# A change to a kernel

A Trainium2 kernel in raw Bass. Each change is traced through the code before it is run; then its result is given, and at the end why.

## The inputs

From the reference program:

~~~python
D_MODEL = 1024
BATCH = 1
SEQ = 256
DEPTH = 2
N_A_LAYERS = DEPTH // 2
N_B_LAYERS = DEPTH - N_A_LAYERS
N_DENSE = (DEPTH + 1) // 2
N_MOE = DEPTH // 2
RMS_EPS = 1e-6
A_HEADS = 4
A_INNER = D_MODEL
A_HEAD_DIM = A_INNER // A_HEADS
A_CONV = 4
A_CHUNK = 64
B_HEADS = 16
B_HEAD_DIM = D_MODEL // B_HEADS
B_KV_GROUPS = 4
B_REP = B_HEADS // B_KV_GROUPS
CMP_LEN = 32
CMP_STRIDE = 16
CMP_HIDDEN = 256
SEL_BLOCK = 64
SEL_TOPN = 16
WINDOW = 512
NSA_Q_BLOCK = 32
FORCED_SCORE = 1e4
FFN_DENSE = 2816
N_EXPERTS = 8
TOP_K = 2
FFN_EXPERT = 3584
FFN_TOKEN_BLOCK = 128
kernel_name = "yoco_mlstm_nsa_moe_block"
_drawn_inputs = setup_inputs
def setup_inputs(seed: int = 0) -> dict:
    key = jax.random.key(seed)
    ks = jax.random.split(key, 24)
    f32 = jnp.float32
    def nrm(k, shape, s):
        return jax.random.normal(k, shape, f32) * s
    D = D_MODEL
    HD = B_HEADS * B_HEAD_DIM
    GD = B_KV_GROUPS * B_HEAD_DIM
    i_bias = nrm(ks[4], (N_A_LAYERS, A_HEADS), 0.1)
    f_bias = jnp.linspace(3.0, 6.0, A_HEADS, dtype=f32)[None, :] + nrm(ks[5], (N_A_LAYERS, A_HEADS), 0.1)
    return {
        "x": nrm(ks[0], (BATCH, SEQ, D), 1.0),
        "norm_mix": 1.0 + nrm(ks[1], (DEPTH, D), 0.02),
        "norm_ffn": 1.0 + nrm(ks[2], (DEPTH, D), 0.02),
        "a_w_in": nrm(ks[3], (N_A_LAYERS, D, 4 * A_INNER + 2 * A_HEADS), D ** -0.5),
        "a_b_gate": jnp.concatenate([i_bias, f_bias], axis=-1),
        "a_conv": nrm(ks[6], (N_A_LAYERS, A_CONV, 2 * A_INNER), A_CONV ** -0.5),
        "a_norm_h": 1.0 + nrm(ks[7], (N_A_LAYERS, A_INNER), 0.02),
        "a_w_out": nrm(ks[8], (N_A_LAYERS, A_INNER, D), A_INNER ** -0.5),
        "norm_kv": 1.0 + nrm(ks[9], (D,), 0.02),
        "b_w_kv": nrm(ks[10], (D, 6 * GD), D ** -0.5),
        "b_cmp_pos": nrm(ks[11], (CMP_LEN, 2, B_HEAD_DIM), 0.02),
        "b_cmp_w1": nrm(ks[12], (2, CMP_LEN * B_HEAD_DIM, CMP_HIDDEN), (CMP_LEN * B_HEAD_DIM) ** -0.5),
        "b_cmp_w2": nrm(ks[13], (2, CMP_HIDDEN, B_HEAD_DIM), CMP_HIDDEN ** -0.5),
        "b_w_q": nrm(ks[14], (N_B_LAYERS, D, HD + 3 * B_HEADS), D ** -0.5),
        "b_b_gate": nrm(ks[15], (N_B_LAYERS, 3 * B_HEADS), 0.02),
        "b_w_out": nrm(ks[16], (N_B_LAYERS, HD, D), HD ** -0.5),
        "f_w_gu": nrm(ks[17], (N_DENSE, D, 2 * FFN_DENSE), D ** -0.5),
        "f_w_down": nrm(ks[18], (N_DENSE, FFN_DENSE, D), FFN_DENSE ** -0.5),
        "m_router": nrm(ks[19], (N_MOE, D, N_EXPERTS), D ** -0.5),
        "m_w_gu": nrm(ks[20], (N_MOE, N_EXPERTS, D, 2 * FFN_EXPERT), D ** -0.5),
        "m_w_down": nrm(ks[21], (N_MOE, N_EXPERTS, FFN_EXPERT, D), FFN_EXPERT ** -0.5),
        "norm_final": 1.0 + nrm(ks[22], (D,), 0.02),
    }
def setup_inputs(seed=0):
    import zlib
    import numpy as np
    out = dict(_drawn_inputs(seed))
    spreads = {}
    factors = {'norm_kv': 2.724, 'b_cmp_pos': 3.321, 'b_b_gate': 5.025, 'norm_final': 2.824}
    for name, (base, spread) in spreads.items():
        noise = np.random.default_rng([zlib.crc32(name.encode()), seed]).standard_normal(out[name].shape)
        drawn = base * np.exp(spread * noise) if base else spread * noise
        out[name] = __import__('jax').numpy.asarray(drawn.astype(out[name].dtype))
    for name, factor in factors.items():
        out[name] = (out[name] * factor).astype(out[name].dtype)
    return out
~~~

## The kernel

This version passes the check below. Parts that the changes do not touch are left out, as marked.

~~~python
import concourse.bass as bass
from concourse import mybir
from contextlib import ExitStack
P = 128
D, T = 1024, 256
NT, KD = T // P, D // P
HA, DA = 4, 256
HB, DB, G, R = 16, 64, 4, 4
NC_, CL, CS = 15, 32, 16
CH = 256
FD, NE, FE = 2816, 8, 3584
# ... lines 12 to 20 stand in the diff
UP_SLOTS, DOWN_SLOTS = 28, 14
JOB_SLOTS = UP_SLOTS + DOWN_SLOTS
PAIRS, PAIRS_MAX = NE // 2, NE // 2 + 4
CAP_B = 64
COLS = 2 * PAIRS_MAX + 2
XW = 2 * 16 * G * NC_ + 12
# ... lines 27 to 33 stand in the diff
C_BIF = C_CONV + 64
C_BG = C_BIF + 2
C_POS = C_BG + 48
# ... lines 37 to 40 left out
def trunk(nc, x, packed, wts, moe, norm_ffn1, norm_final, out):
# ... lines 42 to 46 left out
    def sb(name, shape, dt=F32, at=None):
        size = 4
        for n in shape[1:]:
            size *= n
        if at is None:
            at = edge[0]
            edge[0] = (at + size + 31) // 32 * 32
        return nc.alloc_sbuf_tensor_at(name, list(shape), dt, offset=at), at
    raw, raw_at = sb("raw", [P, RAW, SLOT])
    w_hi, _ = sb("w_hi", [P, SPLIT, SLOT], FR)
    w_lo, _ = sb("w_lo", [P, RAW, SLOT], FR, raw_at)
    xs, _ = sb("xs", [P, NT, D])
    xn, xn_at = sb("xn", [P, NT, D])
    ht_hi, ht_at = sb("ht_hi", [P, KD, T], FR)
    ht_lo, _ = sb("ht_lo", [P, KD, T], FR)
    at_hi, a0 = sb("at_hi", [P, 22 * T], FR)
    at_lo, _ = sb("at_lo", [P, 22 * T], FR)
    arena_end = edge[0]
    pk, pk_at = sb("pk", [P, C_END])
    ws_hi, _ = sb("ws_hi", [P, KD, WS + NE], FR)
    ws_lo, _ = sb("ws_lo", [P, KD, WS], FR)
    sg, sg_at = sb("sg", [P, NT, 512])
    av, _ = sb("av", [P, NT, 512])
    ident, ident_at = sb("ident", [P, P])
    tri_mask, _ = sb("tri_mask", [P, T])
    small, small_at = sb("small", [P, 512])
    sel_oh, _ = sb("sel_oh", [P, NT, P])
    slot_iota, _ = sb("slot_iota", [P, P])
    rows, _ = sb("rows", [4, 8, T], F32, sg_at)
    o = a0
    qk, _ = sb("qk", [P, 16, T], F32, o); o += 16 * T * 4
    va, _ = sb("va", [P, NT, HA, DA + 1], F32, o); o += NT * HA * (DA + 1) * 4
    og, _ = sb("og", [P, NT, D], F32, o); o += NT * D * 4
    wd, _ = sb("wd", [P, HA, 384], F32, o); o += HA * 384 * 4
    pd, _ = sb("pd", [P, 2, 384], F32, o); o += 2 * 384 * 4
    nsel, _ = sb("nsel", [4, HA, P], F32, o); o += HA * P * 4
    assert o <= arena_end
    o = a0
    kt, _ = sb("kt", [P, 2, G, T], F32, o); o += 2 * G * T * 4
    vv, _ = sb("vv", [P, NT, 2, G * DB], F32, o); o += NT * 2 * G * DB * 4
    qt, _ = sb("qt", [P, 8, T], F32, o); o += 8 * T * 4
    ct_at = o
    ct, _ = sb("ct", [P, 2, G, T], F32, o); o += 2 * G * T * 4
    xf_at = o
    xf, _ = sb("xf", [P, XW], F32, o); o += (XW * 4 + 31) // 32 * 32
    hidt, _ = sb("hidt", [P, 2, 2, G * NC_], F32, o); o += 4 * G * NC_ * 4
    vbd, _ = sb("vbd", [P, G, R * DB], F32, o); o += G * R * DB * 4
    dat, _ = sb("dat", [P, NT, T], F32, o); o += NT * T * 4
    att, _ = sb("att", [P, 2, 2, 32], F32, o); o += 128 * 4
    gat, _ = sb("gat", [P, NT, 48], F32, o); o += 96 * 4
# ... lines 97 to 106 stand in the diff
    pct, _ = sb("pct", [P, NT, 512], F32, xn_at)
    rows_b, _ = sb("rows_b", [P, 512], F32, xn_at)
    y_hi, _ = sb("y_hi", [P, D], FR, xn_at)
    y_lo, _ = sb("y_lo", [P, D], FR, xn_at + D * 4)
    y_b, _ = sb("y_b", [P, 512], F32, xn_at)
    g1b, _ = sb("g1b", [P, D], F32, sg_at)
    gfb, _ = sb("gfb", [P, D], F32, ht_at)
    dcb, dcb_at = sb("dcb", [P, NT, HB, NC_])
    cval, _ = sb("cval", [P, NT, NC_])
    q_scale, _ = sb("q_scale", [P, HB // 2])
    slope_row, _ = sb("slope_row", [P, HB], F32, dcb_at + 128)
    ones, _ = sb("ones", [P, P])
    tri1, _ = sb("tri1", [P, P])
    tri8, _ = sb("tri8", [P, NE, NE])
    hk_hi, hk_at = sb("hk_hi", [P, KD, T], FR)
    hk_lo, _ = sb("hk_lo", [P, KD, T], FR)
    more_at = (hk_at, pk_at - SLOT * 4)
    assert KD * T * 4 == SLOT * 4 and pk_at - SLOT * 4 == a0 + 22 * T * 4 + 28 * P * 4 and pk_at + SLOT * 4 <= sg_at
    more = [sb(f"more{i}", [P, 2, SLOT], F32, at)[0] for i, at in enumerate(more_at)]
    more_lo = [sb(f"more_lo{i}", [P, 2, SLOT], FR, at)[0] for i, at in enumerate(more_at)]
    at_b, _ = sb("at_b", [P, 28, CAP_B])
    selt, _ = sb("selt", [P, 2, 2 * P], FR, sg_at + 512 * 4)
    gcol, _ = sb("gcol", [P, 2])
    xb, _ = sb("xb", [P, KD, CAP_B], F32, ht_at + 4 * T * 4)
    iot, _ = sb("iot", [P, NE])
    tab, _ = sb("tab", [1, 32], I32)
    posj, _ = sb("posj", [P, NT, COLS])
    gatej, _ = sb("gatej", [P, NT, COLS])
    consts, _ = sb("consts", [P, 4])
    stats, _ = sb("stats", [P, 64])
    cmx, _ = sb("cmx", [P, 2, HB])
    kc, _ = sb("kc", [P, G, 48])
    big8, _ = sb("big8", [P, 2, NT * NE * NE], F32, dcb_at)
    lgt, _ = sb("lgt", [P, NT, P], F32, dcb_at)
    rt, _ = sb("rt", [P, 16, NT * NE])
    picks, _ = sb("picks", [P, 12, NE], F32, dcb_at)
    pwork, _ = sb("pwork", [P, NT, 8, NE], F32, dcb_at + 12 * NE * 4)
    sgb, _ = sb("sgb", [P, 2, 256], F32, ht_at + KD * T * 4 + 4 * T * 4)
    avb, _ = sb("avb", [P, 2, 256], F32, ht_at + KD * T * 4 + 6 * T * 4)
    assert edge[0] <= nc.sbuf_usable_end, edge[0]
    B = [ctx.enter_context(nc.psum_tensor(f"bank{i}", [P, 512], F32)) for i in range(8)]
    def sem(name):
        return ctx.enter_context(nc.semaphore(name))
# ... lines 150 to 160 left out
    s_y, s_xu = sem("y_ready"), sem("x_updated")
# ... lines 162 to 175 left out
    s_w2, s_kc = sem("compressed"), sem("compressed_copied")
    s_qc = sem("q_copied")
    s_ng, s_ngb, s_nge = sem("nsa_gates"), sem("nsa_gates_biased"), sem("nsa_gates_exp")
# ... lines 179 to 187 stand in the diff
    s_selm, s_rank, s_tab = sem("chosen"), sem("ranked"), sem("jobs_ready")
    s_sel, s_gs, s_sgc = sem("one_hot"), sem("places"), sem("places_copied")
    s_gt = sem("gathered_transposed")
# ... lines 191 to 197 left out
    FF0, DN0, KV0, W10, VV0, BO0, N0 = 20, 42, 53, 59, 65, 67, 71
# ... lines 199 to 241 left out
    for n in range(N_TABLE):
        b = buffer(n)
        before = newest.get(b)
# ... lines 245 to 254 left out
        step = load_count[n + 3 * ROUND] - load_count[n + 2 * ROUND]
# ... lines 256 to 269 left out
    def weights(buf, n, b):
        at = w_hi[:, hi_order(n) % SPLIT, :] if buf is w_hi else slot_raw(n) if buf is raw else slot_lo(n)
        return at.rearrange("p (a b) -> p a b", b=b)
    def head(n):
        return n // HB, n % HB
    def slope(h):
        return float(2.0 ** (-8.0 * (h + 1) / HB))
    def pair_banks(p):
        return (B[0], B[1]) if p % 2 else (B[2], B[3])
    def turn_bank(item):
        return B[4 + TURN_RING.index(item) % 2]
    def copied_turns(item):
# ... lines 282 to 292 stand in the diff
        return (B[4], B[5]) if h == HA - 1 else (B[6], B[7])
    def tile_ready(engine, sem_, c, t, n):
        if t == 0:
            engine.wait_ge(sem_, c + 1)
        else:
            engine.wait_ge(s_used, n + 1)
# ... lines 299 to 306 left out
    block = ctx.enter_context(nc.Block())
# ... lines 308 to 365 left out
    def _(pool):
        n = [0]
        g = nc.gpsimd
        def step(ins):
            n[0] += 1
            ins.then_inc(s_pc, 1)
            pool.wait_ge(s_pc, n[0])
        step(g.memset(ident[:], 0.0))
        step(g.affine_select(out=ident[:], in_=ident[:], compare_op=ALU.not_equal, fill=1.0, base=0,
                             pattern=[[-1, P]], channel_multiplier=1))
# ... lines 376 to 380 left out
        step(g.affine_select(out=nsel[:], in_=nsel[:], compare_op=ALU.not_equal, fill=-1.0, base=0,
                             pattern=[[-1, HA], [0, P]], channel_multiplier=1))
        step(g.memset(tri_mask[:], 0.0))
        step(g.affine_select(out=tri_mask[:, 0:P], in_=tri_mask[:, 0:P], compare_op=ALU.is_ge, fill=NEG,
                             base=0, pattern=[[1, P]], channel_multiplier=-1))
# ... lines 386 to 413 left out
        step(g.affine_select(out=tri1[:], in_=tri1[:], compare_op=ALU.is_gt, fill=0.0, base=0,
                             pattern=[[1, P]], channel_multiplier=-1))
        step(g.memset(tri8[:], 1.0))
        step(g.affine_select(out=tri8[:], in_=tri8[:], compare_op=ALU.is_gt, fill=0.0, base=0,
                             pattern=[[1, NE], [-1, NE]], channel_multiplier=0))
# ... lines 419 to 424 left out
        pool.wait_ge(s_xu, 8)
        for t in range(NT):
            step(g.iota(dat[:, t, :], [[-1, T]], base=t * P, channel_multiplier=1, allow_small_or_imprecise_dtypes=True))
            step(g.affine_select(out=dat[:, t, :], in_=dat[:, t, :], compare_op=ALU.is_ge, fill=-NEG,
                                 base=t * P, pattern=[[-1, T]], channel_multiplier=1))
        step(g.memset(xf[:, XW - 12:XW], 0.0))
        step(g.memset(kc[:], 0.0))
# ... lines 432 to 437 stand in the diff
        step(g.tensor_tensor(stats[:, 13:14], stats[:, 13:14], stats[:, 20:21], ALU.add))
        norm_tile(3, 1)
# ... lines 440 to 447 left out
    def _(act):
        a = nc.scalar.activation
        done = [0]
        def split_to(m):
            while done[0] <= min(m, N0 - 1 + TURN):
                n = done[0]
                if is_split(n):
                    act.wait_ge(landed[lander(n)], landing(0, n))
                    if n >= SPLIT:
                        act.wait_ge(s_used, hi_free(n))
                    a(w_hi[:, hi_order(n) % SPLIT, :], slot_raw(n), ACT.Copy).then_inc(s_hi, 1)
                done[0] += 1
        def square(i, t, updates=None, dst=xn):
            if updates is not None:
                act.wait_ge(s_xu, updates + 2 * (t + 1))
            else:
                act.wait_ge(s_x[t], 16)
            a(dst[:, t, :], xs[:, t, :], ACT.Square, accum_out=stats[:, 4 * i + t:4 * i + t + 1]).then_inc(s_sq, 1)
# ... lines 466 to 468 left out
        def tile_high(t, gain, base, banks, pairs=range(4)):
            for b in pairs:
                act.wait_ge(s_xt, base + 4 * t + b + 1)
                for k in (2 * b, 2 * b + 1):
                    ins = a(ht_hi[:, k, t * P:(t + 1) * P], B[banks[b]][:, (k % 2) * P:(k % 2 + 1) * P], ACT.Copy,
                            scale=pk[:, C_GAIN + 8 * gain + k:C_GAIN + 8 * gain + k + 1])
                ins.then_inc(s_hth, 1)
        def ht_high(p, gain, base, dst=ht_hi, banks=(0, 1, 2, 3)):
# ... lines 477 to 487 left out
        a(ws_hi[:, :, 0:WS], pk[:, C_WS:C_END].rearrange("p (k n) -> p k n", k=KD), ACT.Copy).then_inc(s_wshi, 1)
# ... lines 489 to 493 left out
        def em_rows():
# ... lines 495 to 497 left out
            a(small[:, 16:32], B[5][:, 0:16], ACT.Copy).then_inc(s_colc, 1)
# ... lines 499 to 515 left out
        for c in range(2):
            split_to(V0 + 2 * c + 1 + AHEAD)
            for t in range(NT):
                tile_ready(act, s_v, c, t, V0 + 2 * c + 1)
                a(va[:, t, 2 * c:2 * c + 2, 0:DA], B[2 + t - 2 * c][:, :].rearrange("p (h d) -> p h d", h=2),
                  ACT.Copy).then_inc(s_vc, 1)
# ... lines 522 to 555 left out
        def act_high(bank, dst, n):
            act.wait_ge(s_tp, n)
            a(dst, bank, ACT.Copy).then_inc(s_tph, 1)
# ... lines 559 to 579 left out
        for i in range(4):
# ... lines 581 to 584 left out
            if i < 2:
                a(ct[0:64, i, 0::2, :], lower, ACT.Copy).then_inc(s_kva, 1)
                a(ct[64:128, i, 0::2, 0:T - 1], lower[:, :, 1:T], ACT.Copy).then_inc(s_kva, 1)
            else:
                a(kt[0:64, i - 2, 0::2, :], lower, ACT.Copy).then_inc(s_kva, 1)
                a(kt[64:128, i - 2, 0::2, :], lower, ACT.Copy).then_inc(s_kva, 1)
# ... lines 591 to 602 left out
        a(sc[0:WS, 2, 0:T], B[2][0:WS, 0:T], ACT.Copy).then_inc(s_sfc, 1)
        q_copied(2)
        act.wait_ge(s_hidt, 1)
        a(hidt[:].rearrange("p c h n -> p h c n"),
          B[4][:, 0:2 * P].rearrange("p (h c n) -> p h c n", h=2, c=2)[:, :, :, 0:G * NC_], ACT.Copy).then_inc(s_hidc, 1)
        act.wait_ge(s_ngb, 2)
        a(gat[:].rearrange("p t n -> p (t n)"), gat[:].rearrange("p t n -> p (t n)"), ACT.Exp, scale=-1.0).then_inc(s_nge, 1)
        q_copied(3)
        act.wait_ge(s_w2, 1)
        for odd in range(2):
            rows_ = slice(64 * odd, 64 * odd + 64)
            a(kc[rows_, :, 32 * odd:32 * odd + NC_], B[5][rows_, 0:G * NC_].rearrange("p (g n) -> p g n", g=G),
              ACT.Copy).then_inc(s_kc, 1)
        split_to(BO0)
        def v_copied(t):
# ... lines 618 to 621 left out
            a(vv[:, t, :, :], B[7][:, :].rearrange("p (b d) -> p b d", b=2), ACT.Copy).then_inc(s_vvc, 1)
        def cmp_exp(t):
            act.wait_ge(s_cb, t + 1)
            a(pc[:, :, 0:NC_], pc[:, :, 0:NC_], ACT.Exp).then_inc(s_ce, 1)
        def cmp_copied(t):
            act.wait_ge(s_at, copied_turns(("c", t)))
            a(pct[:, t, :], turn_bank(("c", t))[:, :], ACT.Copy).then_inc(s_atc, 1)
        def head_exp(n):
# ... lines 630 to 695 stand in the diff
        split_to(N0 - 1 + TURN)
        def gathered_high(h, bank, a_job):
            act.wait_ge(s_gt, a_job * 2 + (h + 1))
            a(ht_hi[:, 2 * h:2 * h + 2, :].rearrange("p k (o t) -> p (k o) t", o=2),
              bank[:, :].rearrange("p (k t) -> p k t", k=4), ACT.Copy).then_inc(s_gah, 1)
        def rows_b_copied(bank, b_job):
            act.wait_ge(s_gab, b_job + 1)
            a(rows_b[:], bank[:, :], ACT.Copy).then_inc(s_grb, 1)
        def gathered_b(bank, b_job):
            act.wait_ge(s_gtb, b_job + 1)
            a(xb[:].rearrange("p (o k) t -> p o k t", o=2), bank[:, :].rearrange("p (k o t) -> p o k t", k=4, o=2),
              ACT.Copy).then_inc(s_gb, 1)
        def places_copied(job, k):
            act.wait_ge(s_gs, job + 1)
            a(gcol[:, k:k + 1], B[6][:, 2 * P:2 * P + 1], ACT.Copy).then_inc(s_gc, 1)
            a(selt[:, k, :], B[6][:, 0:2 * P], ACT.Copy).then_inc(s_sgc, 1)
# ... lines 712 to 714 left out
        def phase(i, first, up, up_plus, down, gather, gather_job):
# ... lines 716 to 718 left out
            def split(m):
                while nxt[0] <= min(m, length - 1 + (TURN if gather is not None else 0)):
                    n = first + nxt[0]
                    if is_split(n):
                        act.wait_ge(landed[lander(n)], landing(i, n))
                        act.wait_ge(s_used, hi_freed(i, n))
                        a(w_hi[:, hi_order(n) % SPLIT, :], slot_raw(n), ACT.Copy).then_inc(s_hi, 1)
                    nxt[0] += 1
            def used(m):
                act.wait_ge(s_used, i * (2 * JOB_SLOTS) + (first + m + 1))
            def high_a(c, plus):
                act.wait_ge(s_tp, (i + plus) * 7 + (11 + c + 1))
                a(at_hi[:, 4 * c * P:(4 * c + 4) * P], B[4 + c % 2][:, :], ACT.Copy).then_inc(s_tph, 1)
# ... lines 732 to 735 left out
            def turned_b(c):
                act.wait_ge(s_bt, i * 7 + (c + 1))
                src = B[4 + c % 2][:, 0:256].rearrange("p (b o t) -> p o b t", b=2, o=2)
                a(at_b[:, 4 * c:4 * c + 4, :].rearrange("p (o b) t -> p o b t", o=2), src, ACT.Copy).then_inc(s_bat, 1)
            for m in range(DOWN_SLOTS):
# ... lines 741 to 745 left out
                last = up_slot(c, h, 1, paired)
# ... lines 747 to 772 left out
            if down is not None:
                act.wait_ge(s_gc, i * 2 + (down + 1))
                if down == 0:
                    for h in range(2):
# ... lines 777 to 780 left out
                        a(y_hi[:, h * 512:(h + 1) * 512], B[2 + h][:, :], ACT.Copy, scale=gcol[:, 0:1]).then_inc(s_yh, 1)
                else:
                    used(length - 1)
                    a(y_b[:], B[0 if up is None else 2][:, :], ACT.Copy, scale=gcol[:, 1:2]).then_inc(s_yb, 1)
# ... lines 785 to 798 left out
        for n in range(4):
            t, half = divmod(n, 2)
            w = slice(half * 512, half * 512 + 512)
            act.wait_ge(s_xu, rounds * 8 + (17 + n))
# ... lines 803 to 805 left out
    def _(dve):
        v = nc.vector
        done, ch = [0], [0]
        def split_to(m):
            while done[0] <= min(m, N0 - 1 + TURN):
                n = done[0]
                if is_split(n):
                    dve.wait_ge(s_hi, splits_before(n) + 1)
                    v.tensor_tensor(slot_lo(n), slot_raw(n), w_hi[:, hi_order(n) % SPLIT, :].bitcast(F32),
                                    ALU.subtract).then_inc(s_lo, 1)
                done[0] += 1
        def step(ins):
            ch[0] += 1
            ins.then_inc(s_dc, 1)
            dve.wait_ge(s_dc, ch[0])
        def normed_tile(i, t):
            dve.wait_ge(s_rstd, NT * i + t + 1)
            v.tensor_scalar(xn[:, t, :], xs[:, t, :], stats[:, 4 * i + 2 + t:4 * i + 3 + t], None,
                            ALU.mult).then_inc(s_xn, 1)
# ... lines 825 to 827 left out
        def tile_low(p, t, gain, banks, pairs=range(4)):
            for b in pairs:
                dve.wait_ge(s_hth, 8 * p + 4 * t + b + 1)
                for k in (2 * b, 2 * b + 1):
                    dst = ht_lo[:, k, t * P:(t + 1) * P]
                    ins = v.scalar_tensor_tensor(dst, B[banks[b]][:, (k % 2) * P:(k % 2 + 1) * P],
                                                 pk[:, C_GAIN + 8 * gain + k:C_GAIN + 8 * gain + k + 1],
                                                 ht_hi[:, k, t * P:(t + 1) * P].bitcast(F32), ALU.mult, ALU.subtract)
                ins.then_inc(s_htl, 1)
# ... lines 837 to 843 left out
        def residual(stage, banks, last_slot, parts=range(4)):
            for n in parts:
                b = banks[n]
                t, half = divmod(n, 2)
                if n < 3:
                    dve.wait_ge(s_y, 3 * stage + n + 1)
                else:
                    dve.wait_ge(s_used, last_slot + 1)
                xv = xs[:, t, half * 512:(half + 1) * 512]
                v.tensor_tensor(xv, xv, B[b][:, :], ALU.add).then_inc(s_xu, 1)
        normed(0)
        dve.wait_ge(s_hi, 1)
        first = slice(0, SLOT // 2), slice(SLOT // 2, SLOT)
# ... lines 857 to 907 left out
        def weighted(h):
# ... lines 909 to 912 left out
            v.scalar_tensor_tensor(pd[:, h % 2, :], B[4 + h % 2][:, 0:384], DA ** -0.5, wd[:, h, :],
                                   ALU.mult, ALU.mult).then_inc(s_p, 1)
# ... lines 915 to 956 left out
        def dense_low(c):
            for b in range(2 if c < 5 else 1):
                dve.wait_ge(s_tph, 2 * c + b + 1)
                dst = slice((4 * c + 2 * b) * T, (4 * c + 2 * b + 2) * T)
                v.tensor_tensor(at_lo[:, dst], B[4 + b][:, :], at_hi[:, dst].bitcast(F32), ALU.subtract).then_inc(s_tpl, 1)
        for c in range(6):
# ... lines 963 to 968 left out
            for t in range(NT):
# ... lines 970 to 973 left out
                v.scalar_tensor_tensor(av[:, t, 0:width], B[2 + t][:, 0:width], stats[:, 6 + t:7 + t], sg[:, t, 0:width],
                                       ALU.mult, ALU.mult).then_inc(s_mul, 1)
# ... lines 976 to 981 left out
        def token_blocks():
            for c in range(2):
                dve.wait_ge(s_kva, 2 * c + 2)
                dve.wait_ge(s_kvd, 2 * c + 2)
                dst = xf[:, 960 * c:960 * c + 960].rearrange("p (j n) -> p j n", j=16)
# ... lines 987 to 1011 left out
        for n, col in enumerate((8, 36)):
            v.tensor_tensor(gat[:, :, 24 * n:24 * n + 24],
                            B[2][:, T:T + 2 * WS].rearrange("p (t n) -> p t n", t=2)[:, :, col:col + 24],
                            pk[:, C_BG + 24 * n:C_BG + 24 * n + 24].rearrange("p (o n) -> p o n", o=1)
                            .broadcast_to([P, 2, 24]), ALU.add).then_inc(s_ngb, 1)
# ... lines 1017 to 1021 left out
        def cmp_bias(t):
            dve.wait_ge(s_cs, t + 1)
            if t:
                dve.wait_ge(s_at, copied_turns(("c", 0)))
# ... lines 1026 to 1039 left out
        def cmp_probs(t):
# ... lines 1041 to 1045 left out
            v.tensor_tensor(p, p, cmx[:, 1, :].rearrange("p (h o) -> p h o", o=1).broadcast_to([P, HB, NC_]),
                            ALU.mult).then_inc(s_cp, 1)
        def head_bias(n):
            t, h = head(n)
            lk = P * (t + 1)
            dve.wait_ge(s_as, n + 1)
            if n >= SC:
# ... lines 1053 to 1125 stand in the diff
                pos = posj[:, t, j].rearrange("p (o n) -> p o n", o=1).broadcast_to([P, P // cap, cap])
                v.tensor_tensor(sel_oh[:, t, :].rearrange("p (o n) -> p o n", n=cap), iota, pos,
                                ALU.is_equal).then_inc(s_sel, 1)
# ... lines 1129 to 1144 left out
        v.tensor_tensor(r[1], L, r[4][:, :, 0:1].broadcast_to([P, NT, NE]), ALU.subtract).then_inc(s_le, 1)
# ... lines 1146 to 1179 left out
        def job_tables(part):
# ... lines 1181 to 1197 left out
            elif part == 3:
                v.tensor_scalar(large, order, 4.5, None, ALU.is_gt).then_inc(s_dc, 1)
                v.tensor_scalar(number, order, 2.0, -1.0, ALU.mult, ALU.add).then_inc(s_dc, 1)
# ... lines 1201 to 1244 left out
        for part in range(3):
# ... lines 1246 to 1249 left out
        for part in range(3, 6):
            job_tables(part)
        split_to(N0 - 1 + TURN)
        def phase(i, first, up, up_plus, down, gather, gather_job):
# ... lines 1254 to 1264 left out
            def low_a(c, plus):
                dve.wait_ge(s_tph, (i + plus) * 7 + (11 + c + 1))
                dst = slice(4 * c * P, (4 * c + 4) * P)
# ... lines 1268 to 1279 left out
            for m in range(DOWN_SLOTS):
# ... lines 1281 to 1283 left out
                last = up_slot(c, h, 1, paired)
# ... lines 1285 to 1342 left out
    def _(pe):
        mm = nc.tensor.matmul
# ... lines 1345 to 1364 left out
        def turned_x(t, stage, halves, banks):
            for h in halves:
                pe.wait_ge(s_xu, 4 * stage + 2 * t + h + 1)
                for k in range(4 * h, 4 * h + 4):
                    ins = nc.tensor.transpose(B[banks[k // 2]][:, (k % 2) * P:(k % 2 + 1) * P], xs[:, t, k * P:(k + 1) * P],
                                              ident[:])
                    if k % 2:
                        ins.then_inc(s_xt, 1)
# ... lines 1373 to 1381 left out
        def features(n, bank, fresh=None, hi=ht_hi, lo=ht_lo):
# ... lines 1383 to 1391 left out
        def wide(n, b, banks, kt0, nkt, first, last, sem_, hi=hth, lo=htl, fresh=None):
# ... lines 1393 to 1402 left out
        def down(n, banks, kt0, first, last, hi=hth, lo=htl, fresh=None):
# ... lines 1404 to 1415 left out
        def down_two(n, banks, kt0, first, last, turns, fresh=None):
# ... lines 1417 to 1435 left out
        def small_features(bank, fresh=None):
# ... lines 1437 to 1490 left out
        def numerator(h):
# ... lines 1492 to 1501 left out
            mm(n1[:, 0:DA + 1], p[:, T:384], va[:, 1, h, :], start=False, stop=True).then_inc(s_num, 1)
# ... lines 1503 to 1585 left out
        for half in range(2):
            for c in range(2):
                pe.wait_ge(landed[lander(W10 + 2 * half + c)], landing(0, W10 + 2 * half + c))
            for j in range(8):
                jj = 8 * half + j
                for c in range(2):
                    n = W10 + 2 * half + c
                    at = 960 * c + 60 * jj
# ... lines 1594 to 1601 left out
        small_tokens(B[2], sc[0:WS, 2, 0:T]).then_inc(s_ng, 1)
# ... lines 1603 to 1605 left out
        for hb in range(2):
            ins = nc.tensor.transpose(B[4][:, hb * P:(hb + 1) * P], hid[:, hb * P:(hb + 1) * P], ident[:])
# ... lines 1608 to 1610 left out
        def turn_free(item):
            at = TURN_RING.index(item) - 2
            if at >= 0:
# ... lines 1614 to 1621 stand in the diff
            t = head(2 * p)[0]
            lk = P * (t + 1)
            if p >= 2:
                pe.wait_ge(s_ab, 4 * (p - 1))
            for j in range(2):
                h = head(2 * p + j)[1]
                lo = 64 * j
                mm(pair_banks(p)[j][:, 0:2 * lk], qt[lo:lo + 64, h // 2, t * P:(t + 1) * P], kt[lo:lo + 64, :, h // R, 0:lk],
                   start=True, stop=True).then_inc(s_as, 1)
        def values(i, t, ks):
# ... lines 1632 to 1637 stand in the diff
            if ks[-1] == KD - 1:
                if t == 0:
                    if i == 1:
                        ins.then_inc(s_vt, 1)
                else:
                    ins.then_inc(s_used, 1)
# ... lines 1644 to 1649 left out
        def cmp_transposed(t):
            turn_free(("c", t))
            pe.wait_ge(s_cp, t + 1)
            for g in range(G):
                ins = nc.tensor.transpose(turn_bank(("c", t))[:, g * P:(g + 1) * P],
                                          pc[:, g * R:(g + 1) * R, :].rearrange("p h n -> p (h n)"), ident[:])
            ins.then_inc(s_at, 1)
# ... lines 1657 to 1699 stand in the diff
                          weights(w_hi, BO0 + n, 1024)[:, k, w], weights(w_lo, BO0 + n, 1024)[:, k, w],
                          first and k == 0, last and k == 1)
            return ins
# ... lines 1703 to 1710 stand in the diff
        pe.wait_ge(s_ngb, 2)
        pair_scores(0)
        pe.wait_ge(s_hidc, 1)
        w2 = pk[:, C_W2:C_W2 + 256].rearrange("p (c h d) -> p c h d", c=2, h=2)
        for top in (0, 64):
            for hb in range(2):
                mm(B[5][top:top + 64, 0:G * NC_], w2[:, 0, hb, :], hidt[:, 0, hb, :], start=hb == 0, stop=hb == 1)
        for g in range(G):
            for hb in range(2):
                ins = mm(B[6][0:NC_, g * DB:(g + 1) * DB], hidt[:, 1, hb, g * NC_:(g + 1) * NC_], w2[:, 1, hb, :],
# ... lines 1721 to 1723 left out
        pair_scores(1)
        values(0, 0, range(4))
        pe.wait_ge(s_kc, 2)
# ... lines 1727 to 1772 stand in the diff
                if half == 1:
                    ins.then_inc(s_used, 1)
                    if n == 2:
                        turned_x(1, 2, (0,), banks_x)
                elif n == 3:
                    ins.then_inc(s_y, 1)
# ... lines 1779 to 1785 stand in the diff
                ins.then_inc(s_lgt, 1)
        pe.wait_ge(s_wslo, 2)
        logits(0, range(0, 4))
        turned_x(1, 2, (1,), banks_x)
        logits(0, range(4, KD))
        logits(1, range(KD))
        for t in range(NT):
            pe.wait_ge(s_lgc, t + 1)
# ... lines 1794 to 1797 left out
        mm(B[1][:, 2 * NE:4 * NE], ones[:], rt[:, 5, :], start=True, stop=True).then_inc(s_rank, 1)
# ... lines 1799 to 1830 left out
        def gu(i, n, s, bank, kind):
            half = s % 2
            if kind == 0:
                wait_split(i, n)
                for k in range(4):
                    kk = 4 * half + k
                    block = slice((kk % 2) * P, (kk % 2) * P + P)
# ... lines 1838 to 1847 left out
        def down_part(i, n, d, kind, to=2):
            if kind == 0:
                wait_split(i, n)
                pe.wait_ge(s_tpl, i * 7 + (11 + d // 2 + 1))
                for half in range(2):
                    for k in range(2):
                        kk = 2 * d + k
                        block, w = slice(kk * P, (kk + 1) * P), slice(half * 512, half * 512 + 512)
# ... lines 1856 to 1859 left out
            else:
                wait_raw(i, n, to == 0 and d == DOWN_SLOTS - 1)
# ... lines 1862 to 1877 left out
        def phase(i, first, up, up_plus, down, gather_at, gather_job, following):
# ... lines 1879 to 1966 left out
            for n, b in enumerate(scatter_banks(gather_at is None)):
# ... lines 1968 to 1973 left out
                else:
                    own = slice(64 * half, 64 * half + 64)
# ... lines 1976 to 2037 left out
    for n, part in enumerate(parts):
# ... lines 2039 to 2041 left out
        for n, part in enumerate(gated(kp(f["m_w_gu"][0, e]), kp(f["m_w_down"][0, e]), FE)):
# ... lines 2043 to 2052 left out
~~~

## The check

Each version is built for the chip and then run in the instruction-level simulator with its race detector on. The run must end, and the outputs must be finite and agree with the reference within bounds. A version can fail by a data race, a semaphore race, a deadlock, NaN or inf, wrong values, a read of memory that it has not written, or a refusal by the build. The simulator fills memory that was never written with NaN and refuses most reads of bytes that still belong to an earlier tile.

## Change 1, to the kernel above

~~~diff
--- before.py
+++ after.py
@@ -12,9 +12,8 @@
 EPS = 1e-6
 NEG = -1e30
 HP = HB // 2
-TURN_RING = ([("s", 0), ("p", 0), ("c", 0), ("p", 1), ("p", 2), ("p", 3), ("s", 1), ("p", 4), ("p", 5), ("p", 6), ("c", 1), ("p", 7)]
-             + [("h", n) for n in range(HB, HB + 4)] + [("f", 0), ("f", 1)] + [("h", n) for n in range(HB + 4, 2 * HB)]
-             + [("f", 2), ("f", 3)])
+TURN_RING = ([("s", 0), ("p", 0), ("c", 0), ("p", 1), ("p", 2), ("s", 1), ("p", 3), ("p", 4), ("p", 5), ("c", 1), ("p", 6), ("p", 7)]
+             + [("h", n) for n in range(HB, 2 * HB)])
 SLOT = 2048
 RAW, EXTRA, SPLIT = 8, 4, 4
 RING = RAW + EXTRA
@@ -27,7 +26,7 @@
 XM = 64
 AHEAD = 3
 MOE_AHEAD = 5
-SC = 4
+SC = 6
 TURN = 4
 C_GAIN = 0
 C_CONV = C_GAIN + 56
@@ -97,10 +96,9 @@
     coef, _ = sb("coef", [P, 2, 32], F32, o); o += 64 * 4
     assert o <= arena_end, (o, arena_end)
     hid, _ = sb("hid", [P, CH], F32, small_at)
-    sc, _ = sb("sc", [P, SC, 512], F32, xf_at)
-    pt, _ = sb("pt", [P, 4, 4, P], F32, sg_at)
-    xo, _ = sb("xo", [P, NT, D], F32, ct_at)
-    scaled, _ = sb("scaled", [P, 2 * P], F32, xn_at + NT * 512 * 4)
+    sc, _ = sb("sc", [P, 4, 512], F32, xf_at)
+    sc_more, _ = sb("sc_more", [P, SC - 4, 512], F32, xn_at + NT * 512 * 4)
+    pt = [sb("pt_even", [P, 4, 2, 2, P], F32, sg_at)[0], sb("pt_odd", [P, 4, 2, 2, P], F32, ct_at)[0]]
     pc, _ = sb("pc", [P, HB, 32], F32, small_at)
     hg, _ = sb("hg", [P, NT, D], F32, a0 + 28 * P * 4)
     junk, _ = sb("junk", [P, NT, D], F32, a0)
@@ -179,9 +177,9 @@
     s_cs, s_cb, s_ce, s_cp = sem("cmp_scores"), sem("cmp_biased"), sem("cmp_exp"), sem("cmp_probs")
     s_as, s_ab, s_ae = sem("att_scores"), sem("att_biased"), sem("att_exp")
     s_vt, s_vvc = sem("values_of_tile"), sem("values_copied")
-    s_at, s_atc, s_av = sem("att_transposed"), sem("att_t_copied"), sem("att_pair_products")
-    s_ev, s_xo = sem("att_pair_read"), sem("att_pair_out")
-    s_aot, s_aoh, s_aol = sem("att_out_transposed"), sem("att_out_hi"), sem("att_out_lo")
+    s_cf, s_scd, s_scp = sem("coefficients_ready"), sem("second_branch_scaled"), sem("first_branch_scaled")
+    s_at, s_atc, s_av = sem("att_transposed"), sem("att_t_copied"), sem("att_group_products")
+    s_aoh, s_aol = sem("att_out_hi"), sem("att_out_lo")
     s_hgx = sem("gained")
     s_lg, s_le, s_lex = sem("logits"), sem("logits_shifted"), sem("logits_exp")
     s_lgt, s_lgc = sem("logits_turned"), sem("logits_copied")
@@ -282,11 +280,9 @@
         return len([i for i in TURN_RING[:TURN_RING.index(item) + 1] if i[0] in "pch"])
     def prob_turn(n):
         return ("p", n // 2) if n < HB else ("h", n)
-    def prob_place(n):
-        return (n // 2 if n < HB else HP + n - HB) % 4
-    OUT_BANKS = (7, 7, 2, 0)
-    def out_ready(engine, p):
-        engine.wait_ge(s_av, p + 1)
+    def probs(n):
+        return sc[:, n % SC, :] if n % SC < 4 else sc_more[:, n % SC - 4, :]
+    OUT_BANKS = (7, 2, 3, 0)
     def conv_bank(s, b):
         return B[s % 3][:, b * 256:b * 256 + 256] if s else B[6 + b][:, 0:256]
     def num_banks(h):
@@ -432,6 +428,10 @@
         g.memset(vbd[:], 0.0).then_inc(s_const, 1)
         pool.wait_ge(s_hidt, 1)
         g.memset(pc[:], 0.0).then_inc(s_const, 1)
+        for m in range(2 * HB):
+            part = probs(m)[:, 0:P * (head(m)[0] + 1)]
+            pool.wait_ge(s_cf, m // 2 + 1)
+            g.tensor_scalar(part, part, coef[:, 0, m:m + 1], None, ALU.mult).then_inc(s_scp, 1)
         norm_tile(3, 0)
         pool.wait_ge(s_sq, NT * 3 + 2)
         pool.wait_ge(s_sqh, 1)
@@ -630,66 +630,67 @@
             lk = P * (head(n)[0] + 1)
             for b in range(2):
                 act.wait_ge(s_ab, 2 * n + b + 1)
-                v = sc[:, n % SC, b * lk:(b + 1) * lk]
+                v = probs(n)[:, b * lk:(b + 1) * lk]
                 a(v, v, ACT.Exp, bias=att[:, 0, b, n:n + 1], scale=-1.0, accum_out=att[:, 1, b, n:n + 1]).then_inc(s_ae, 1)
         def turned_copied(n):
             item = prob_turn(n)
+            grp, pair, odd = n // R, n % R // 2, n % 2
             act.wait_ge(s_at, copied_turns(item))
-            before = n - 8 if n < HB else 2 * (n - HB + HP - 4) if n - HB < 4 else n - 4
-            if before >= 0:
-                out_ready(act, before // 2)
-            a(pt[:, prob_place(n), :, :], turn_bank(item)[:, :].rearrange("p (b q) -> p b q", b=4), ACT.Copy).then_inc(s_atc, 1)
-        def final_high(f):
-            t, half = divmod(f, 2)
-            act.wait_ge(s_aot, f + 1)
-            a(ht_hi[:, 4 * half:4 * half + 4, t * P:(t + 1) * P],
-              turn_bank(("f", f))[:, :].rearrange("p (k q) -> p k q", k=4), ACT.Copy).then_inc(s_aoh, 1)
+            if grp >= 2:
+                act.wait_ge(s_av, grp - 1)
+            if n < HB:
+                a(pt[grp % 2][:, 0:2, :, pair, :], turn_bank(item)[:, :].rearrange("p (o b q) -> p b o q", o=2, b=2),
+                  ACT.Copy).then_inc(s_atc, 1)
+            else:
+                a(pt[grp % 2][:, :, odd, pair, :], turn_bank(item)[:, :].rearrange("p (b q) -> p b q", b=4), ACT.Copy).then_inc(s_atc, 1)
+        def group_high(grp):
+            t, g = divmod(grp, G)
+            act.wait_ge(s_av, grp + 1)
+            a(ht_hi[:, 2 * g:2 * g + 2, t * P:(t + 1) * P],
+              B[6][:, 0:2 * P].rearrange("p (k q) -> p k q", k=2), ACT.Copy).then_inc(s_aoh, 1)
         head_exp(0)
         head_exp(1)
         for r in range(R):
             a(vbd[32 * r:32 * r + NC_, :, r * DB:(r + 1) * DB],
               B[6][0:NC_, 0:G * DB].rearrange("p (g d) -> p g d", g=G), ACT.Copy).then_inc(s_kc, 1)
-        for p in range(2 * HP):
+        for p in range(2 * HP + 1):
             if p + 1 < 2 * HP:
                 head_exp(2 * p + 2)
-            if p in (0, 5):
-                cmp_exp(p // 5)
-            turned_copied(2 * p + (p < HP))
+            if p in (0, 4):
+                cmp_exp(p // 4)
+            if p:
+                turned_copied(2 * p - 2 + (p <= HP))
             if p + 1 < 2 * HP:
                 head_exp(2 * p + 3)
-            if p >= HP:
-                turned_copied(2 * p + 1)
+            if p > HP:
+                turned_copied(2 * p - 1)
             if p == 0:
                 v_copied(0)
+            if p == 1:
                 cmp_copied(0)
-            if p == 2:
-                split_to(BO0 + 1)
             if p == 6:
                 cmp_copied(1)
             if p == 7:
                 v_copied(1)
-            if p == 9:
-                final_high(0)
-                final_high(1)
-            if p in (10, 12):
-                split_to(BO0 + 2 + (p - 10) // 2)
-        final_high(2)
-        final_high(3)
-        out_ready(act, 2 * HP - 1)
+            if p >= 3 and p % 2:
+                group_high((p - 3) // 2)
+            if p in (4, 6, 8):
+                split_to(BO0 + p // 2 - 1)
+        group_high(2 * G - 1)
         act.dma_start(g1b[:], norm_ffn1.partition_broadcast(P).rearrange("p a d -> p (a d)")).then_inc(s_g1b, 16)
         square(3, 0, 8)
         split_to(N0)
-        tile_high(0, 6, 24, (1, 3, 6, 7))
+        tile_high(0, 6, 24, (1, 7, 6, 2))
         split_to(N0 + 1)
-        tile_high(1, 6, 24, (4, 5, 2, 0), (0, 1))
+        tile_high(1, 6, 24, (4, 5, 3, 0), (0, 1))
         act.wait_ge(s_xu, 11)
         a(xn[:, 1, 0:512], xs[:, 1, 0:512], ACT.Square, accum_out=stats[:, 20:21]).then_inc(s_sqh, 1)
         act.wait_ge(s_xu, 12)
         a(xn[:, 1, 512:D], xs[:, 1, 512:D], ACT.Square, accum_out=stats[:, 13:14]).then_inc(s_sq, 1)
-        tile_high(1, 6, 24, (4, 5, 2, 0), (2, 3))
+        tile_high(1, 6, 24, (4, 5, 3, 0), (2, 3))
         for t in range(NT):
             act.wait_ge(s_lgt, t + 1)
-            a(lgt[0:2 * NE, t, :], B[1 + 2 * t][0:2 * NE, 0:P], ACT.Copy).then_inc(s_lgc, 1)
+            a(lgt[0:2 * NE, t, :], B[1 + 6 * t][0:2 * NE, 0:P], ACT.Copy).then_inc(s_lgc, 1)
         act.wait_ge(s_le, 1)
         a(rt[:, 2, :], rt[:, 1, :], ACT.Exp).then_inc(s_lex, 1)
         split_to(N0 + 2)
@@ -1053,73 +1054,59 @@
                 dve.wait_ge(s_at, copied_turns(prob_turn(n - SC)))
             for b in range(2):
                 part = slice(b * lk, (b + 1) * lk)
-                v.tensor_tensor_reduce(sc[:, n % SC, part], pair_banks(n // 2)[n % 2][:, part], dat[:, t, 0:lk], slope(h), -3.0 * NEG,
+                v.tensor_tensor_reduce(probs(n)[:, part], pair_banks(n // 2)[n % 2][:, part], dat[:, t, 0:lk], slope(h), -3.0 * NEG,
                                        ALU.add, ALU.min, att[:, 0, b, n:n + 1]).then_inc(s_ab, 1)
-        def pair_coefs(p):
+        def pair_scaled(p):
             n, (t, h) = 2 * p, head(2 * p)
+            lk = P * (t + 1)
             dve.wait_ge(s_ae, 4 * p + 4)
             step(v.reciprocal(coef[:, :, n:n + 2], att[:, 1, :, n:n + 2]))
-            step(v.tensor_tensor(coef[:, :, n:n + 2], coef[:, :, n:n + 2],
-                                 gat[:, t, 3 * h:3 * h + 6].rearrange("p (n b) -> p b n", b=3)[:, 1:3, :], ALU.mult))
-        def pair_out(p):
-            out_ready(dve, p)
-            t, h = head(2 * p)
-            bank = B[6]
-            if p:
-                dve.wait_ge(s_xo, p)
-            n, dst = 2 * p, xo[:, t, h * DB:(h + 2) * DB]
-            step(v.tensor_tensor(scaled[:].rearrange("p (b n d) -> p b n d", b=2, n=2),
-                                 bank[:, 0:2 * P].rearrange("p (b n d) -> p b n d", b=2, n=2),
-                                 coef[:, :, n:n + 2].rearrange("p b (n o) -> p b n o", o=1).broadcast_to([P, 2, 2, DB]), ALU.mult))
-            v.tensor_tensor(dst, scaled[:, 0:P], bank[:, 2 * P:3 * P], ALU.add).then_inc(s_ev, 1)
-            dve.wait_ge(s_ev, p + 1)
-            v.tensor_tensor(dst, dst, scaled[:, P:2 * P], ALU.add).then_inc(s_xo, 1)
-        def final_low(f):
-            t, half = divmod(f, 2)
-            dve.wait_ge(s_aoh, f + 1)
-            dst = (slice(0, P), slice(4 * half, 4 * half + 4), slice(t * P, (t + 1) * P))
-            v.tensor_tensor(ht_lo[dst], turn_bank(("f", f))[:, :].rearrange("p (k q) -> p k q", k=4), ht_hi[dst].bitcast(F32),
+            v.tensor_tensor(coef[:, :, n:n + 2], coef[:, :, n:n + 2],
+                            gat[:, t, 3 * h:3 * h + 6].rearrange("p (n b) -> p b n", b=3)[:, 1:3, :], ALU.mult).then_inc(s_cf, 1)
+            dve.wait_ge(s_cf, p + 1)
+            for m in (n, n + 1):
+                part = probs(m)[:, lk:2 * lk]
+                v.tensor_scalar(part, part, coef[:, 1, m:m + 1], None, ALU.mult).then_inc(s_scd, 1)
+        def group_low(grp):
+            t, g = divmod(grp, G)
+            dve.wait_ge(s_aoh, grp + 1)
+            dst = (slice(0, P), slice(2 * g, 2 * g + 2), slice(t * P, (t + 1) * P))
+            v.tensor_tensor(ht_lo[dst], B[6][:, 0:2 * P].rearrange("p (k q) -> p k q", k=2), ht_hi[dst].bitcast(F32),
                             ALU.subtract).then_inc(s_aol, 1)
         dve.wait_ge(s_const, 4)
         head_bias(0)
         head_bias(1)
         for p in range(2 * HP):
-            if p == 10:
-                final_low(0)
-                final_low(1)
-            if p == 2 * HP - 1:
-                residual(2, OUT_BANKS, N0 - 1, (0,))
             if p + 1 < 2 * HP:
                 head_bias(2 * p + 2)
                 head_bias(2 * p + 3)
             if p in (0, 4):
                 cmp_bias(p // 4)
-            pair_coefs(p)
-            if p in (0, 5):
+            pair_scaled(p)
+            if p in (1, 5):
                 cmp_sums(p // 5)
                 cmp_probs(p // 5)
-            if p:
-                pair_out(p - 1)
-            if p == 3:
-                split_to(BO0 + 1)
-            if p in (10, 12):
-                split_to(BO0 + 2 + (p - 10) // 2)
-        pair_out(2 * HP - 1)
-        final_low(2)
-        final_low(3)
+            if p >= 4 and p % 2 == 0:
+                group_low((p - 4) // 2)
+            if p in (5, 7, 9):
+                split_to(BO0 + (p - 3) // 2)
+            if p == 2 * HP - 1:
+                residual(2, OUT_BANKS, N0 - 1, (0,))
+        group_low(2 * G - 2)
+        group_low(2 * G - 1)
         def gained(t):
             dve.wait_ge(s_rstd, NT * 3 + t + 1)
             dve.wait_ge(s_g1b, 16)
             v.scalar_tensor_tensor(hg[:, t, :], xs[:, t, :], stats[:, 14 + t:15 + t], g1b[:], ALU.mult, ALU.mult).then_inc(s_hgx, 1)
         residual(2, OUT_BANKS, N0 - 1, (1,))
         split_to(N0)
-        tile_low(5, 0, 6, (1, 3, 6, 7))
+        tile_low(5, 0, 6, (1, 7, 6, 2))
         split_to(N0 + 1)
         residual(2, OUT_BANKS, N0 - 1, (2,))
         gained(0)
-        tile_low(5, 1, 6, (4, 5, 2, 0), (0, 1))
+        tile_low(5, 1, 6, (4, 5, 3, 0), (0, 1))
         residual(2, OUT_BANKS, N0 - 1, (3,))
-        tile_low(5, 1, 6, (4, 5, 2, 0), (2, 3))
+        tile_low(5, 1, 6, (4, 5, 3, 0), (2, 3))
         def one_hot(j, cap=P):
             for t in range(NT):
                 iota = slot_iota[:, 0:cap].rearrange("p (o n) -> p o n", o=1).broadcast_to([P, P // cap, cap])
@@ -1614,8 +1601,6 @@
                 kind, n = before = TURN_RING[at]
                 if kind == "s":
                     pe.wait_ge(s_cb, n + 1)
-                elif kind == "f":
-                    pe.wait_ge(s_aol, n + 1)
                 else:
                     pe.wait_ge(s_atc, copied_turns(before))
         def pair_scores(p):
@@ -1632,6 +1617,8 @@
             n = VV0 + i
             if ks[0] == 0:
                 wait_slot(n)
+                if t:
+                    pe.wait_ge(s_vvc, 1)
             for k in ks:
                 ins = mm3(B[7][:, i * 256:(i + 1) * 256], hk_hi[:, k, t * P:(t + 1) * P], hk_lo[:, k, t * P:(t + 1) * P],
                           weights(w_hi, n, 256)[:, k, :], weights(w_lo, n, 256)[:, k, :], k == 0, k == KD - 1)
@@ -1657,43 +1644,36 @@
         def probs_turned(n):
             item = prob_turn(n)
             turn_free(item)
-            pe.wait_ge(s_ae, 2 * (n + 1))
+            pe.wait_ge(s_scd, n + 1)
+            pe.wait_ge(s_scp, n + 1)
             heads = (n - 1, n) if n < HB else (n,)
             blocks = 2 * (head(n)[0] + 1)
             for j, m in enumerate(heads):
                 for b in range(blocks):
                     at = (j * blocks + b) * P
-                    ins = nc.tensor.transpose(turn_bank(item)[:, at:at + P], sc[:, m % SC, b * P:(b + 1) * P], ident[:])
+                    ins = nc.tensor.transpose(turn_bank(item)[:, at:at + P], probs(m)[:, b * P:(b + 1) * P], ident[:])
             ins.then_inc(s_at, 1)
-        def pair_products(p):
-            t, h = head(2 * p)
-            g, first, bank = h // R, h % R, B[6]
+        def group_products(grp):
+            t, g = divmod(grp, G)
             pe.wait_ge(s_vvc, t + 1)
             pe.wait_ge(s_kc, 6)
-            if p:
-                pe.wait_ge(s_ev, p)
-            pe.wait_ge(s_atc, max(copied_turns(prob_turn(2 * p + 1)), copied_turns(("c", t))))
-            for j in range(2):
-                n = 2 * p + j
-                for b in range(2):
-                    for k in range(t + 1):
-                        block = (j if t == 0 else 0) * 2 + b * (t + 1) + k
-                        mm(bank[:, b * P + j * DB:b * P + (j + 1) * DB], pt[:, prob_place(n), block, :],
-                           vv[:, k, b, g * DB:(g + 1) * DB], start=k == 0, stop=k == t)
-            own = slice(32 * first, 32 * first + 64)
-            mm(bank[:, 2 * P:3 * P], pct[own, t, g * P:(g + 1) * P], vbd[own, g, first * DB:(first + 2) * DB],
-               start=True, stop=True).then_inc(s_av, 1)
-        def final_turned(f):
-            t, half = divmod(f, 2)
-            turn_free(("f", f))
-            pe.wait_ge(s_xo, HP * (t + 1))
-            for k in range(4):
-                ins = nc.tensor.transpose(turn_bank(("f", f))[:, k * P:(k + 1) * P], xo[:, t, (4 * half + k) * P:(4 * half + k + 1) * P],
-                                          ident[:])
-            ins.then_inc(s_aot, 1)
+            if grp:
+                pe.wait_ge(s_aol, grp)
+            pe.wait_ge(s_atc, max(copied_turns(prob_turn(R * grp + R - 1)), copied_turns(("c", t))))
+            last = 2 * t + 1
+            for block in range(2 * t + 2):
+                b, k = divmod(block, t + 1)
+                for odd in range(2):
+                    ins = mm(B[6][64 * odd:64 * odd + 64, 0:2 * P], vv[:, k, b, g * DB:(g + 1) * DB],
+                             pt[grp % 2][:, block, odd, :, :].rearrange("p a q -> p (a q)"), start=block == 0, stop=block == last)
+                if block == 0:
+                    for pair in range(2):
+                        mm(B[6][:, pair * P:(pair + 1) * P], vbd[:, g, pair * P:(pair + 1) * P], pct[:, t, g * P:(g + 1) * P],
+                           start=False, stop=False)
+            ins.then_inc(s_av, 1)
         def out_part(t, half, n, ks, first, last):
             wait_slot(BO0 + n)
-            pe.wait_ge(s_aol, 2 * t + n // 2 + 1)
+            pe.wait_ge(s_aol, G * t + n + 1)
             w = slice(half * 512, half * 512 + 512)
             for k in ks:
                 ins = mm3(B[OUT_BANKS[2 * t + half]][:, :], hth(2 * n + k, t), htl(2 * n + k, t),
@@ -1703,8 +1683,10 @@
         def first_tile_out(parts):
             for i in parts:
                 half, n, k = i // 8, i // 2 % 4, i % 2
+                if i == 0:
+                    pe.wait_ge(s_vvc, 2)
                 if i == 8:
-                    pe.wait_ge(s_xu, 9)
+                    pe.wait_ge(s_ab, 4 * (2 * HP - 1))
                 ins = out_part(0, half, n, (k,), n == 0, n == 3)
                 if i % 8 == 7:
                     ins.then_inc(s_y, 1)
@@ -1727,46 +1709,39 @@
         cmp_scores(0)
         values(0, 0, range(4, KD))
         late_values = [(i, k) for i in range(2) for k in range(KD)]
-        for p in range(HP):
-            pair_scores(p + 2)
-            if p >= 2:
-                for i, k in late_values[3 * (p - 2):3 * (p - 1) if p < HP - 1 else None]:
-                    values(i, 1, (k,))
-            if p:
-                pair_products(p - 1)
-            probs_turned(2 * p + 1)
+        for p in range(2 * HP + 1):
+            if p + 2 < 2 * HP:
+                pair_scores(p + 2)
             if p == 0:
                 values(1, 0, range(KD))
+            if 2 <= p < HP:
+                for i, k in late_values[3 * (p - 2):3 * (p - 1)]:
+                    values(i, 1, (k,))
+            if p >= 10:
+                first_tile_out((2 * p - 20,))
+            if p:
+                if p > HP:
+                    probs_turned(2 * p - 2)
+                probs_turned(2 * p - 1)
+            if p == 1:
                 cmp_transposed(0)
             if p == 3:
                 cmp_scores(1)
             if p == 6:
                 cmp_transposed(1)
-        for p in range(HP, 2 * HP):
-            if p + 2 < 2 * HP:
-                pair_scores(p + 2)
-            if p >= 11:
-                first_tile_out((2 * p - 22,))
-            pair_products(p - 1)
-            if p >= 11:
-                first_tile_out((2 * p - 21,))
-            probs_turned(2 * p)
-            probs_turned(2 * p + 1)
-            if p == 9:
-                final_turned(0)
-                final_turned(1)
-        first_tile_out((10, 11))
-        pair_products(2 * HP - 1)
-        first_tile_out(range(12, 16))
-        final_turned(2)
-        final_turned(3)
+            if p >= 10:
+                first_tile_out((2 * p - 19,))
+            if p >= 3 and p % 2:
+                group_products((p - 3) // 2)
+        first_tile_out((14, 15))
+        group_products(2 * G - 1)
         for n in range(2):
             for half in range(2):
                 ins = out_part(1, half, n, range(2), n == 0, False)
             ins.then_inc(s_used, 1)
             if n == 0:
-                turned_x(0, 2, (0, 1), (1, 3, 6, 7))
-        banks_x = (4, 5, 2, 0)
+                turned_x(0, 2, (0, 1), (1, 7, 6, 2))
+        banks_x = (4, 5, 3, 0)
         for half in range(2):
             for n in (2, 3):
                 ins = out_part(1, half, n, range(2), False, n == 3)
@@ -1779,7 +1754,7 @@
         def logits(t, ks):
             for k in ks:
                 fresh_tile(5, t, k)
-                to = B[1 + 2 * t][0:2 * NE, 0:P]
+                to = B[1 + 6 * t][0:2 * NE, 0:P]
                 mm(to, ws_hi[:, k, 64:64 + 2 * NE], hth(k, t), start=k == 0, stop=False)
                 ins = mm(to, ws_hi[:, k, 64:64 + 2 * NE], htl(k, t), start=False, stop=k == KD - 1)
             if ks[-1] == KD - 1:
~~~

### Trace

1. Hunks in order.
 - TURN_RING is reordered, its "f" items are gone, SC becomes 6.
 - `sc` keeps 4 slots; `sc_more` (2 slots) sits at xn_at+4096; `pt` becomes two 8192-byte buffers at sg_at and ct_at; `xo` and `scaled` go.
 - Semaphores s_cf, s_scd, s_scp come; s_ev, s_xo, s_aot go.
 - `probs(n)` replaces direct indexing; OUT_BANKS becomes (7,2,3,0).
 - Pool scales branch 0 in place.
 - ACT: new `turned_copied`, `group_high`, loop of 17 trips, new tile banks.
 - DVE: `pair_scaled`, `group_low`, new split places.
 - PE: wait on s_vvc in `values`, `group_products`, new loop, logits of tile 1 in B7.

2. Space. `pt_even` is 4·2·2·128·4 = 8192 bytes, exactly sg plus av. `pt_odd` is 8192 bytes at ct_at, exactly ct (2·4·256·4), ending at xf_at. `sc` is 8192 bytes as before. `sc_more` is 4096 bytes at xn_at+4096, ending with xn; pct fills xn_at to +4096. Does `sc` hit hidt? It covers a0+28672 to 36864, and hidt starts at a0+36416, inside slot 3. Tile 0 heads write only 1024 bytes of slot 3 (to 35840); the first tile 1 head there is n=21, long after the w2 matmuls read hidt. `edge` does not move.

3. Ring order against PE. Before the loop comes s0. Trip 1: `probs_turned(1)` = p0, then c0. Trip 2: p1. Trip 3: p2, s1. Trips 4 and 5: p3, p4. Trip 6: p5, c1. Trips 7 and 8: p6, p7. Trip 9: h16, h17. Trip 16: h30, h31. This is the ring exactly. ACT copies p0, c0 in trip 1, p1 to p4 in 2 to 5, p5, c1 in 6, p6, p7, then h16, h17 in 9, so s_atc and s_at share `copied_turns`. Banks alternate, and `turn_free` waits for the item two earlier: p4 (index 7) waits `s_cb` 2 for s1, c1 waits for p4's copy.

4. Score slots. Head 6 takes slot 0 and waits `copied_turns(prob_turn(n - SC))` = p0 = 1. Head 10 waits for p2 = 4, PE trip 3. Head 28 waits for h22, PE trip 12. Each transpose follows both scalings, so PE's s_at covers all earlier accesses. `pair_scores(p)` waits s_ab 4(p-1), which counts all biases of pair p-2.

5. In-place scaling. DVE waits `s_ae` 4p+4, takes the reciprocal through `step`, multiplies by the gate and raises s_cf. Pool waits `s_cf` m//2+1 and scales columns 0:lk by coef[:,0,m]; DVE waits s_cf p+1 and scales lk:2lk by coef[:,1,m]. The bytes are disjoint. Can PE read early? `pe.wait_ge(s_scd, n + 1)` and `s_scp, n + 1` cover both heads for odd n below 16, and head n above. Pool's operands are SBUF only, which is legal. Later coef writes touch other columns.

6. pt layout. For tile 0, turned blocks sit at (j·2+b)·128; `"p (o b q) -> p b o q"` stores block b, odd o, pair n%4//2. For tile 1, the four blocks are b·2+k, matching `divmod(block, t + 1)`. The rhs `pt[...][:, block, odd, :, :]` is [128, 256] ordered pair, q. The output at partition 64·odd+d, column pair·128+q, is head 4g+2·pair+odd, hence feature block 2g+pair, as `group_high` stores and `out_part` reads with 2n+k.

7. Accumulation in B6. At block 0, odd=0 starts on partitions 0:64 and odd=1 on 64:128, then two vbd matmuls add over all 128 partitions without start. Does the second start erase the first's bits? The Trainium skill's page "PSUM — Partial Sum Buffer" states that a start clears the bank only on the 32-partition quadrants written, so quadrants 0 and 1 keep theirs. All bits of columns 0:256 are set when vbd's product arrives. Later blocks use start False. The compressed product now contracts over all 128 rows: vbd is zero off its diagonal from Pool's memset, and pc columns 15:32 were zeroed, so pct has no unwritten rows.

8. B6 reuse. `group_products(grp)` waits s_aol grp, DVE waits s_aoh, ACT waits s_av: a closed chain. The first group waits s_kc 6, so the compressed values were read. pt reuse: ACT waits `s_av, grp - 1` for grp≥2, the completion of grp-2.

9. Deadlock, early trips. DVE trip 0 biases heads 2 and 3 and cmp, and scales pair 0 (s_ae 4, done by ACT before its loop). DVE trip 1 biases 4 and 5 from `pair_scores(2)` of PE trip 0, scales pair 1 (s_ae 8, ACT trip 0), then does cmp_probs(0). PE trip 1 then turns p0 and c0. Middle: PE trip 3 issues s1 and group 0; ACT trip 3 does high 0; DVE trip 4 does cmp_bias(1), then low 0; ACT trip 4 exponentiates cmp 1; PE trip 5 does group 1 with s_aol 1. DVE trip 5 waits for BO0+1's split, done by ACT in trip 4; trips 7 and 9 likewise follow ACT 6 and 8. Value slots finish on PE in trips 4 and 7, before those splits could need them; `hi_free` is not shown.

10. Last trips. PE trip 13 ends i=7 and raises s_y 7; DVE trip 15 takes `residual` part 0. PE trip 16 needs s_scd 32 from DVE trip 15. Then `group_products(7)` needs s_aol 7, from `group_low(6)` after the DVE loop, fed by ACT trip 15. No cycle is found. Parts 0 to 15 are each issued once: 2p-20 and 2p-19 for p 10 to 16, then 14 and 15.

11. Output banks. B7 waits s_vvc 2. B2 starts at i=8 after s_ab 60, so heads 28 and 29 were read; that count covers B3 too. B0 and B1 (pair 15) were read before s_scd 32. Late values write B7 after `s_vvc` 1.

12. Can `turned_x(0, ...)` overwrite B6 before `group_low(7)` has read it? Its second half waits s_xu 10, raised by residual part 1, a DVE instruction issued after `group_low(7)`. The same skill page calls the VectorE queue strict FIFO; `tile_low` also signals only its second instruction for two PSUM reads. DVE had waited s_aoh 8, so ACT's read is ordered as well. B7 is rewritten after s_xu 9, B2 after 10, B3 after 11, B0 after 12. B4 and B5 were copied, since group 7 waited for h31.

13. Overlays afterwards. ht is written from ACT trip 3 on; values use hk, and the q products precede s_av on PE. g1b's DMA follows `group_high(7)`, hence s_av 8, so pt_even is dead. Squares into xn come after pct and `sc_more` were read. Logits of tile 1 go to B7 after the tile 0 reads, and ACT reads B[1+6t] to match. The lines turning the logits back are left out; both tiles' banks are free by then.

14. Weighing. No fault follows from the printed lines. The riskiest accesses are B6's two half starts under one full-width accumulation, closed by the quadrant rule, and B6's reuse by `turned_x`, closed by s_xu 10 behind `group_low(7)` in DVE order. The forecast is that the version passes, with some doubt from omitted load gates.

Verdict before the run: it passes the check (chance of passing: 84 in 100).

### Result

The version passed the check. It also gave the right result on a Trainium2 chip.

## Why change 1 passed

A near version failed with a data race:

~~~text
PsumBankConflict: PSUM bank conflict (core 0): PE WRITE(bank6) and the earlier PE WRITE(bank6) both use PSUM bank 6, partitions 0-31, and nothing orders them: the earlier instruction is PE instruction #2247 and engine PE is only synchronized with PE instructions through #2223. PSUM collision: two Tensor Engine matmuls from different row tiles (stationary operands at SBUF partitions 0 and 64, tiling mode 64x128) write the same PSUM bank quadrant (partitions 0-127 and 0-127) without ordering. The PE array runs different row tiles of one tiling mode concurrently; on trn2 this is NRT error 1004 (PSUM_COLLISION) at 4 or more fp32 columns per matmul and silently wrong sums at 1-2 columns.
[cut]
~~~

From that version to this one:

~~~diff
--- before.py
+++ after.py
@@ -1661,15 +1661,14 @@
                 pe.wait_ge(s_aol, grp)
             pe.wait_ge(s_atc, max(copied_turns(prob_turn(R * grp + R - 1)), copied_turns(("c", t))))
-            for pair in range(2):
-                own = slice(64 * pair, 64 * pair + 64)
-                mm(B[6][:, pair * P:(pair + 1) * P], vbd[own, g, pair * P:(pair + 1) * P], pct[own, t, g * P:(g + 1) * P],
-                   start=True, stop=False)
             last = 2 * t + 1
-            for b in range(2):
-                for k in range(t + 1):
-                    block = b * (t + 1) + k
-                    for odd in range(2):
-                        ins = mm(B[6][64 * odd:64 * odd + 64, 0:2 * P], vv[:, k, b, g * DB:(g + 1) * DB],
-                                 pt[grp % 2][:, block, odd, :, :].rearrange("p a q -> p (a q)"), start=False, stop=block == last)
+            for block in range(2 * t + 2):
+                b, k = divmod(block, t + 1)
+                for odd in range(2):
+                    ins = mm(B[6][64 * odd:64 * odd + 64, 0:2 * P], vv[:, k, b, g * DB:(g + 1) * DB],
+                             pt[grp % 2][:, block, odd, :, :].rearrange("p a q -> p (a q)"), start=block == 0, stop=block == last)
+                if block == 0:
+                    for pair in range(2):
+                        mm(B[6][:, pair * P:(pair + 1) * P], vbd[:, g, pair * P:(pair + 1) * P], pct[:, t, g * P:(g + 1) * P],
+                           start=False, stop=False)
             ins.then_inc(s_av, 1)
         def out_part(t, half, n, ks, first, last):
~~~

The easiest place to break is the compressed-branch product inside `group_products`. It adds to all 128 partitions of `B[6]`, the same bank as the value products.

The near version computed it as `vbd[own, ...]` against `pct[own, ...]`, with `own` starting at partition 0 and then at 64. The message reports stationary operands at partitions 0 and 64, tiling mode 64x128, both writing bank 6 with nothing ordering them. The pair is likely these two matmuls. The rule, from the message and the PSUM page, is that different row tiles of one tiling mode may not write one bank quadrant at the same time, even at disjoint columns.

This version passes `vbd[:, g, pair * P:(pair + 1) * P]` and `pct[:, t, g * P:(g + 1) * P]`, so all 128 rows form one row tile. The extra rows contribute nothing, because `vbd` is zeroed off its blocks. The value matmuls split only by output half, with a full-height stationary operand.

The start flags moved as well. By the PSUM page, the near version's second `start=True` would clear pair 0's bits, so the next value product would overwrite pair 0's compressed term (not run separately). Here both starts come first, on quadrants 0-1 and 2-3, and `vbd` adds with `start=False`.

The trace in hindsight. The forecast was right. Step 7 decided it: the start flags and the zero blocks of `vbd` are traced correctly, and it notes that the product "now contracts over all 128 rows". It did not ask whether row tiles could collide in `B[6]`, which is what the near version's run exposed, so the real risk was closed only in part.

Step 11's bank waits hold. Step 12 is false in "B3 after 11": `banks_x` is `(4, 5, 3, 0)`, so B3 belongs to half 1 of `turned_x(1, 2, ...)`, which waits for `s_xu` 12.

Step 9 left `hi_free` open and step 13 assumed left-out lines for the logits banks; the pass found no fault in either for the tested run.

To carry over. When a matmul's operands are sliced to part of the partitions, or such slices are removed, check that matmuls from different row tiles of one tiling mode never write one PSUM bank quadrant unordered, and that no later start clears bits a following accumulation needs.
